# A change to a kernel

A Trainium2 kernel in raw Bass. Each change is traced through the code before it is run; then its result is given, and at the end why.

## The inputs

From the reference program:

~~~python
D_MODEL = 1024
BATCH = 1
SEQ = 256
DEPTH = 1
HEAD_DIM = 64
MIX_WIDTH = D_MODEL
WIDTH_A = MIX_WIDTH // 2
WIDTH_B = MIX_WIDTH - WIDTH_A
N_HEADS_A = WIDTH_A // HEAD_DIM
DIFF_V_DIM = 2 * HEAD_DIM
N_HEADS_B = WIDTH_B // DIFF_V_DIM
DILATED_PATTERNS = ((128, 1), (512, 4), (2048, 16))
D_FF = 2816
CONV_WIDTH = 3
NUM_BUCKETS = 32
MAX_DISTANCE = 2048
N_BIAS_HEADS = N_HEADS_A + N_HEADS_B
Q_BLOCK = 128
EPS = 1e-6
NEG = -1e30
PROJ_WIDTH = 3 * WIDTH_A + 2 * N_HEADS_B * 2 * HEAD_DIM + WIDTH_B
CTX_LEN = 256
GRID_W = 64
MIX_WIDTH_2 = D_MODEL
HY_WIDTH = MIX_WIDTH_2 // 2
HG_WIDTH = MIX_WIDTH_2 - HY_WIDTH
HG_HEADS = 4
HG_HEAD_DIM = HG_WIDTH // HG_HEADS
HY_ORDER = 2
HY_SHORT = 3
HY_BANDS = 16
HY_POS_DIM = 2 * HY_BANDS + 1
HY_FILTER_HIDDEN = 64
HY_DECAY_TARGET = 1e-2
HY_FAST_DECAY = 0.3
HY_SLOW_DECAY = 1.5
HY_WINDOW_SHIFT = 0.05
CHUNK = 64
N_EXPERTS = 16
CAPACITY_FACTOR = 2
EXPERT_FF = 2 * D_MODEL
IN_COLS = 3 * HY_WIDTH + 5 * HG_WIDTH
def setup_inputs(seed=0):
    out = dict(first_inputs(seed))
    for name, value in second_inputs(seed + 1).items():
        if name != "x":
            out[name + "_2"] = value
    return out
def setup_inputs(seed=0):
    import zlib
    import numpy as np
    out = dict(_drawn_inputs(seed))
    spreads = {}
    factors = {'norm1_g': 3.06,
     'q_norm_a': 7.298,
     'k_norm_a': 8.0,
     'q_norm_b': 6.647,
     'k_norm_b': 6.339,
     'lambda_k1': 7.873,
     'lambda_q2': 8.0,
     'lambda_k2': 8.0,
     'conv_b': 4.768,
     'ctx_2': 8.0,
     'c_ctx_2': 8.0,
     'ada_b_2': 3.243,
     'norm1_g_2': 3.586,
     'hy_conv_b_2': 8.0,
     'hy_freq1_2': 8.0,
     'hy_freq2_2': 8.0,
     'hy_norm_g_2': 6.25,
     'hg_lb_2': 8.0,
     'hg_norm_g_2': 8.0,
     'norm2_g_2': 6.467}
    for name, (base, spread) in spreads.items():
        noise = np.random.default_rng([zlib.crc32(name.encode()), seed]).standard_normal(out[name].shape)
        drawn = base * np.exp(spread * noise) if base else spread * noise
        out[name] = __import__('jax').numpy.asarray(drawn.astype(out[name].dtype))
    for name, factor in factors.items():
        out[name] = (out[name] * factor).astype(out[name].dtype)
    return out
~~~

## The kernel

This version passes the check below. Parts that the changes do not touch are left out, as marked.

~~~python
from contextlib import ExitStack
import numpy as np
import concourse.bass as bass
from concourse import mybir
F32 = mybir.dt.float32
U32 = mybir.dt.uint32
ACT = mybir.ActivationFunctionType
ALU = mybir.AluOpType
AX = mybir.AxisListType
P = 128
D = 1024
T = 256
TT = T // P
KT = D // P
# ... lines 15 to 33 left out
SQ_ID, SQ_ONE, SQ_BLK, SQ_COL, NSQ = 0, P, 2 * P, 3 * P, 3 * P + CAP
A_C, A_CCTX, A_BADA, A_G1, A_G2, A_QA, A_KA, A_QB, A_KB, A_SUB, A_C2, NA = 0, 8, 16, 64, 72, 80, 81, 82, 83, 84, 85, 93
B_ADA, B_G1, B_G2, B_HB, B_HW, B_HN, B_GN, B_B1, B_F1, B_B2, B_F2, B_LB, NB = 0, 48, 56, 64, 76, 112, 116, 117, 118, 119, 120, 121, 137
C_B, C_W0, NC_ = 0, 44, 88
D_W1, D_W2, ND = 0, 44, 88
O_A, O_B, O_SEL, NCOLS = 0, NA, NA + NB, NA + NB + 25
NCONV = NC_ + ND
WIN2 = (0, 1, 2, 3, 6, 7, 10, 11, 12, 13, 4, 5, 14, 15, 8, 9)
HY_U, Q_U, F_U, G_U, I_U = (0, 1, 2, 3, 4, 5), (6, 7), (10, 11, 12, 13), (14, 15), (8, 9)
CTX_U = F_U + I_U
NCTX = 12
GRAM_BANK = (2, 2, 2, 0, 2, 0, 2, 0, 2)
NG = len(GRAM_BANK)
NORM2_FILL = (0, 1, 2, 3, 4, 5)
# ... lines 48 to 53 stand in the diff
    "lambda": ("lam_dot", "lam_exp", "lam_row", "lam_done"),
    "hyena_norm": ("hy_inv", "hy_rstd", "y_normed", "y_turned", "hyena_done"),
    "gate_bound": ("lb_diff", "lb_exp"),
    "hgrn_norm": ("hgrn_done", "o_sq", "o_inv", "o_rstd", "o_normed", "o_turned", "hgrn_ready"),
    "router": ("logits_part", "logits_copied", "logits_done", "row_inv", "row_rstd"),
    "routing": ("router_arg", "router_exp", "affinities", "aff_turned", "places", "places_turned", "first_hot", "places_kept"),
    "final_norm": ("final_inv0", "final_rstd0", "final_inv1", "final_rstd1"),
    "ctx_norm": ("ctx_sq", "ctx_part", "ctx_sum", "ctx_inv", "ctx_rstd"),
    "filter": ("filt_windowed", "filt_abs", "filt_ready"),
}
NORMS = ("n1", "n2", "n3")
AGAIN = {"up_inputs": ("HF_done", 8), "up_sums": ("filt_summed", 2), "up_sum3": ("qk_rstd", 2), "heads_spread": ("w3_done", 8),
         "up_first": ("qk_sum", 2), "up_second": ("w3_done", 10), "up_third": ("scores_done", 16),
         "up_top": ("qk_inv", 2), "up_right": ("max_ready", 16), "up_corner": ("qk_ready", 8),
# ... lines 68 to 74 stand in the diff
        u += [("ada2", m) for m in WUP_FILL.get(i, ())]
    for i in range(FT // 2):
        u += [("wdn", i)]
        u += [("cin", CTX_U[CTX_FILL[i]])] if i in CTX_FILL else []
    u += [("ada2", m) for m in NORM3_FILL]
    u += [("win2", i) for i in WIN2]
    u += [("wout2", i) for i in range(4)]
    return u
def accumulators():
    j = [("xT", "dve")] * 4
    j += [("sin1", "dve"), ("sin2", "dve")] + [("w3", "dve")] * 4
    for i in range(12):
        j.append(("win", "act"))
# ... lines 88 to 98 left out
def constants():
    f = np.float32
    r, c = np.arange(P)[:, None], np.arange(P)[None, :]
    sq0 = np.concatenate([r == c, np.ones((P, P)), r // HD == c // HD, 1 + c[:, 0:CAP] + 0 * r], axis=1).astype(f)
# ... lines 103 to 131 left out
    win = (np.exp(-tl * deltas[None, :]) + f(0.05)).astype(f)
    sel = (np.arange(P)[:, None] == 32 * (np.arange(8) // 2)[None, :] + (np.arange(8) % 2)[None, :]).astype(f)
    sel = np.concatenate([sel, (np.arange(P)[:, None] % 32 == np.arange(NE + 1)[None, :]).astype(f)], axis=1)
    return {"k_sel": sel, "k_sq0": sq0, "k_sq": sq.transpose(1, 0, 2), "k_oh": oh, "k_cnt": cnt.astype(f),
            "k_dft": dft, "k_z": z.T, "k_win": win.reshape(P, TT, C)}
# ... lines 137 to 169 left out
def two_blocks_kernel(nc, a, out):
# ... lines 171 to 184 left out
    unit_jobs = {"win", "wout", "wup", "win2", "wout2", "wdn"}
    ctx = ExitStack()
    with ctx:
        def sb(name, shape, dt=F32):
            return ctx.enter_context(nc.sbuf_tensor(name, shape, dt))
        class Sems(dict):
            def __missing__(self, name):
                if name in CHAIN_OF:
                    return self[CHAIN_OF[name]]
                if name in AGAIN:
                    return self[AGAIN[name][0]]
                self[name] = ctx.enter_context(nc.semaphore(name))
                return self[name]
        S = Sems()
# ... lines 199 to 204 left out
        more = sb("more", [P, 4096])
        colC, colD = more[:, 0:NC_], more[:, NC_:NCONV]
# ... lines 207 to 224 left out
        ident, ones, blk = sq0[:, SQ_ID:SQ_ID + P], sq0[:, SQ_ONE:SQ_ONE + P], sq0[:, SQ_BLK:SQ_BLK + P]
# ... lines 226 to 230 left out
        dftE, t12, ohw = at(88, 2, TT, P), at(92, 512), at(94, 512)
        sinew, relw = at(64, T + 3 * 64), at(66, 12)
        zw, w1w, w2w = sinew[0:33, 0:T], sinew[0:33, T:T + 64], sinew[0:64, T + 64:T + 192]
        lamw = HR[:, 0, 0, 0:4 * HD].rearrange("p (a b) -> p a b", a=4)
        skipw = HR[:, 1, :, :]
        habs = at(32, TT, 4, C)
        qk, vnat = at(0, 8, 2, T), at(52, TT, D)
        sS, sE, sC = at(24, 2, 2, T), at(28, 2, 2, T), at(32, 2, 2, T)
        pT, oT = at(38, 2, 4, P), at(42, KT, T)
        sqq, rq = at(68, 2, 512), at(72, 2, 512)
        sqh = [at(kb, 512) for kb in (68, 70, 72, 74, 64, 66, 48, 50)]
# ... lines 242 to 247 stand in the diff
        aT, tconv = at(60, FT, T), at(0, 2, 4, T)
        masks, dft, unat = at(0, NL, P), at(16, 4, TT, P), at(24, TT, 3 * C)
        Y, y1, y2, znat, tcv = at(36, 2, TT, C), at(44, TT, C), at(48, TT, C), at(52, TT, C), at(56, 2, 2, T)
        qT, gateT, fT, U, vx, ksum = at(60, HG, T), at(64, HG, T), at(68, 2, HG, T), at(76, 2, TT, C), at(92, TT, C), at(88, HG, T)
        fC, uC, kC, vC = at(24, 2, HG, T), at(32, 2, HG, T), at(44, 2, TT, C), at(52, TT, C)
        uA, uB, Sst, AT = [at(4, HG, T), at(20, HG, T)], at(8, HG, T), at(84, 2, HG, P), at(76, TT, HG, T)
        vT = hc.rearrange("p (d h) t -> p d h t", d=2)
        ynat, ysq, osq, onat, yTg = at(88, TT, C), at(68, TT, C), at(68, TT, C), at(72, TT, C), at(88, HG, T)
        xsq, x2 = at(80, KT, T), hn.rearrange("p k t -> p (k t)").rearrange("p (t d) -> p t d", t=TT)
        Hf, If = side[:, 3 * T:3 * T + 4 * C], side[:, 3 * T + 4 * C:3 * T + 8 * C]
        EARLY = (side[:, 0:1024], side[:, 3 * T + 3 * C:3 * T + 5 * C])
# ... lines 259 to 284 left out
        MODROWS = [("ada", i) for i in range(24)] + [("ada2", i) for i in range(24)]
        def mod_rows(g):
            if g == 0:
                return X[:, 1, :], HI[:, 1, 0, :]
            return (L[:, 2, :], modrA) if g < 3 else (X[:, 1, :], modrB)
        csil = small[:, 0:8]
# ... lines 291 to 314 left out
        def again(eng, name, n):
            eng.wait_ge(S[name], AGAIN[name][1] + n)
# ... lines 317 to 336 left out
        PAIR = (more[:, :], at(32, 4096), at(48, 4096), two_slots(4), at(16, 4096), at(0, 4096), two_slots(6), at(64, 4096), two_slots(0), two_slots(2),
# ... lines 338 to 344 left out
        def pair_landed(eng, g):
            eng.wait_ge(S[f"pair{g % NPAIR}_landed"], 16 * (g // NPAIR + 1))
        def paired_rows(v, k):
            return v[:, 256 * (k // 2):256 * (k // 2) + 256].rearrange("p (m x) -> p x m", x=2)[:, k % 2, :]
        def landed(eng, n):
            eng.wait_ge(S[f"slot{n % RING}_landed"], 16 * (n // RING + 1))
# ... lines 351 to 358 left out
        UNIT_SRC = {"ada": "w_ada", "ada2": "ada_w_2", "win": "w_in", "wout": "w_out", "wup": "w_up",
# ... lines 360 to 365 left out
        def _(sp):
# ... lines 367 to 369 left out
            def expert_pair(g):
                e, q = g // NQ, g % NQ
                w, j = (w13[q % 2], q // 2) if q < NP13 else (w2, q - NP13)
                if g < LASTG:
                    sp.dma_start(PAIR[g % NPAIR], w[e, j, :, :]).then_inc(S[f"pair{g % NPAIR}_landed"], 16)
                    return
                sp.dma_start(mslot(g, 0), w[e, j, :, 0:2048]).then_inc(S[f"pair{g % NPAIR}_landed"], 16)
                for c in range(2):
                    sp.dma_start(mslot(g, 1)[:, c * D:c * D + D], w[e, j, :, 2048 + c * D:2048 + c * D + D]).then_inc(S[f"last_half{c}_landed"], 16)
            sp.dma_start(xnat[:, :, :], a["x"].rearrange("b (t p) d -> p (b t) d", p=P)).then_inc(S["x_landed"], 16)
            for n, (kind, i) in enumerate(units):
# ... lines 381 to 385 left out
                elif kind in ("ada", "ada2"):
# ... lines 387 to 392 left out
                sp.dma_start(dst, src).then_inc(S[f"slot{n % RING}_landed"], 16)
# ... lines 394 to 426 left out
            sp.dma_start(mslot(NPAIR, 1), w13[0][1, 0, :, 2048:4096]).then_inc(S[f"pair{NPAIR % NPAIR}_landed"], 16)
# ... lines 428 to 433 left out
                for n in range(2):
                    sp.wait_ge(S["out_ready"], 2 * t + n + 1)
                    sp.dma_start(out[0, t * P:t * P + P, n * 512:n * 512 + 512], outw[:, t, n * 512:n * 512 + 512]).then_inc(S["out_stored"], 16)
            sp.wait_ge(S["out_stored"], 32 * TT)
        @block.gpsimd
        def _(pool):
            def load(dst, src, name):
                pool.dma_start(dst, src).then_inc(S[name], 16)
            load(relw[0:32, :], a["rel_bias"], "small_landed")
            load(ohw[0:32, :], a["k_oh"], "small_landed")
            for i, name in enumerate(("lambda_q1", "lambda_k1", "lambda_q2", "lambda_k2")):
# ... lines 445 to 458 stand in the diff
            nc.gpsimd.tensor_copy(cond2.rearrange("p k (r c) -> p k r c", c=2), csil2.unsqueeze(2).broadcast_to([P, KT, 16, 2])
                                  ).then_inc(S["cond_repeated"], 1)
            pool.wait_ge(S["scores_done"], 16)
            def ada_load(j):
# ... lines 463 to 469 stand in the diff
                w, v = upsum[n % 3], lambda m, k: up_weights(n, m, k)
                up_landed(pool, n)
                if n >= 3:
                    again(pool, "up_second", n - 2)
                G(w[:, 0, :, :], v(1, 0), v(1, 1), ALU.add).then_inc(S["up_sums"], 1)
                again(pool, "up_sums", 3 * n + 1)
                G(w[:, 1, :, :], w[:, 0, :, :], v(0, 0), ALU.subtract).then_inc(S["up_sums"], 1)
                again(pool, "up_sums", 3 * n + 2)
                G(w[:, 3, :, :], v(0, 1), w[:, 1, :, :], ALU.subtract).then_inc(S["up_sums"], 1)
            ada_load(0)
            ada_load(1)
            pool.wait_ge(S["o_copied"], 16)
            for n in range(NUP):
                if n == 1:
                    again(pool, "up_inputs", 2)
# ... lines 485 to 491 stand in the diff
            pool.wait_ge(S["Y_ready"], 2)
            pool.wait_ge(S["second_mods"], 3)
            pool.wait_ge(S["last_gain"], 1)
            pool.dma_start(rw[:, :, :], a["p_router"]).then_inc(S["router_landed"], 16)
            for dst, src in ((gainP, gainH), (shiftP, shiftH)):
                for hh in range(2):
                    for x in range(2):
                        pool.dma_start(dst[64 * hh:64 * hh + 64, 4 * x:4 * x + 4], src[x:P:2, 4 * hh:4 * hh + 4]).then_inc(S["pairs_dealt"], 16)
            nc.gpsimd.memset(rowcol, 0.0).then_inc(S["row_column"], 1)
            pool.wait_ge(S["row_column"], 1)
            nc.gpsimd.memset(rowcol[:, NE:NE + 1], 1.0).then_inc(S["row_column"], 1)
# ... lines 503 to 511 left out
                                        aff[:, :, e].unsqueeze(3).broadcast_to([P, TT, 4, CAP]), ALU.mult).then_inc(S["gates_spread"], 1)
            reached(pool, "places_kept")
            gates_of(slice(0, 1))
            with pool.Fori(0, NE - 1) as i:
                pool.wait_ge(S["gates_turned"], i + 1)
                pool.wait_ge(S["places_spread"], i + 1)
                gates_of(bass.ds(i + 1, 1))
        @block.scalar
        def _(act):
            A = nc.scalar.activation
            def load(dst, src, name):
                act.dma_start(dst, src).then_inc(S[name], 16)
# ... lines 524 to 530 stand in the diff
                for i in range(4):
                    out_of_bank(act, last_job, i)
                    A(hn[:, 2 * i:2 * i + 2, :], hT[:, 2 * i:2 * i + 2, :], ACT.Square).then_inc(S["norm_squares"], 1)
            act.wait_ge(S["cols_landed"], 16)
            A(csil, colA[:, A_C:A_C + 8], ACT.Silu)
            A(csil2[:, :, 0], colA[:, A_C2:A_C2 + 8], ACT.Silu)
# ... lines 537 to 544 stand in the diff
                    act.wait_ge(S["mod_cols_done"], g)
                src, dst = mod_rows(g)
                A(dst, src, ACT.Copy).then_inc(S["mod_rows_copied"], 1)
            def sine(i):
                act.wait_ge(S["sin_arg"], i + 1)
                A(sint[0:64 * i + 64, 2 * i + 1, :], sint[0:64 * i + 64, 2 * i, :], ACT.Sin).then_inc(S["sin_out"], 1)
            sine(0)
            act.wait_ge(S["norm_inverse"], 1)
            A(rs[:, 2, :], rs[:, 1, :], ACT.Sqrt).then_inc(S["norm_root"], 1)
            sine(1)
            copy_mod_rows(0)
            for k in range(KT):
# ... lines 557 to 571 left out
            def raw(i, u):
                j = pos["win"][i]
                act.wait_ge(S["unit_done"], upos[("win", i)] + 1)
# ... lines 575 to 585 left out
            for i in range(12):
                if i == 5:
                    root(0)
                if i == 11:
                    root(1)
                    A(idle, ones[:, 0:1], ACT.Exp)
# ... lines 592 to 610 left out
            def context_squares(i):
                act.wait_ge(S["unit_done"], upos[("win", 11)] + 1)
# ... lines 613 to 617 left out
            for p in range(NP_ + 2):
# ... lines 619 to 629 left out
                        e.then_inc(S["exp_ready"], 1)
                if 1 <= p <= NP_:
                    q = p - 1
                    b = q % 2
                    act.wait_ge(S["inv_ready"], q + 1)
                    for i in range(2 if q < 8 else 1):
                        last = A(sC[:, b, i, :], sC[:, b, i, :], ACT.Copy, scale=rz[:, 2 * b + i:2 * b + i + 1])
                    last.then_inc(S["probs_scaled"], 1)
                if p >= 2:
                    q = p - 2
                    act.wait_ge(S["probs_turned"], q + 1)
                    if q >= 2:
# ... lines 642 to 649 stand in the diff
            for g in range(2):
                A(sqq[:, g, :], oT[:, 4 + 2 * g:6 + 2 * g, :].rearrange("p a b -> p (a b)"), ACT.Square).then_inc(S["sub_sq"], 1)
            for g in range(2):
                act.wait_ge(S["sub_inv"], g + 1)
                A(rq[:, g, :], rq[:, g, :], ACT.Sqrt).then_inc(S["sub_rstd"], 1)
            reached(act, "ctx_inv")
            A(rsc[:, :], rs[:, 1, :], ACT.Sqrt).then_inc(S["ctx_rstd"], 1)
            def norm_act(tag, last_job, shift):
                squares(last_job)
                act.wait_ge(S["norm_inverse"], NORMS.index(tag) + 1)
                A(rs[:, 2, :], rs[:, 1, :], ACT.Sqrt).then_inc(S["norm_root"], 1)
                for k in range(KT):
# ... lines 662 to 668 stand in the diff
                    again(act, "up_corner", n - 2)
                A(upkept[n % 3], L[:, pos["wup"][n] % 4, T:2 * T], ACT.Copy).then_inc(S["up_copied"], 1)
            def first_taps(n):
                i, g = UPS[n]
                j = pos["wup"][n]
                act.wait_ge(S["unit_done"], upos[("wup", i + g * (FT // 2))] + 1)
                if n >= 4:
                    act.wait_ge(S["ffn_act"], i - 1)
                for m in range(2):
                    c = 2 * (i + g * (FT // 2)) + m
                    A(tconv[:, i % 2, 2 * g + m, :], L[:, j % 4, m * T:m * T + T], ACT.Identity,
                      bias=colC[:, C_B + c:C_B + c + 1], scale=colD[:, D_W1 + c:D_W1 + c + 1]).then_inc(S["tap1"], 1)
            for s_ in range(NUP + 3):
                if s_ >= 3:
                    first_taps(s_ - 3)
                if s_ == 7:
                    copy_mod_rows(3)
# ... lines 686 to 703 left out
            for c in range(6):
                if c == 3:
                    copy_mod_rows(4)
# ... lines 707 to 721 left out
            copy_mod_rows(5)
# ... lines 723 to 790 left out
            A(idle, ones[:, 0:1], ACT.Sqrt)
# ... lines 792 to 796 left out
            A(idle, ones[:, 0:1], ACT.Exp)
# ... lines 798 to 817 left out
            A(idle, ones[:, 0:1], ACT.Sqrt)
# ... lines 819 to 826 left out
        def _(dve):
# ... lines 828 to 833 left out
            def done(ins, name):
                ins.then_inc(S[name], 1)
            dve.wait_ge(S["cols_landed"], 16)
            dve.wait_ge(S["cond_ready"], 1)
            done(V.tensor_copy(cond1a, csil.unsqueeze(2).broadcast_to([P, KT, 32])), "cond_repeated")
# ... lines 839 to 841 left out
            def sine_arg(i):
                b, f, nm = ((B_B1, B_F1, "sin1"), (B_B2, B_F2, "sin2"))[i]
                dve.wait_ge(S[nm + "_done"], 1)
                n = 64 * i + 64
                arg, kk = sint[0:n, 2 * i, :], rs[0:n, 1, :]
                done(V.tensor_scalar(arg, L[0:n, pos[nm][0] % 4, 0:T], colB[0:n, b:b + 1], colB[0:n, f:f + 1],
                                     ALU.add, ALU.mult), "lin_emptied_by_dve")
                out_of_bank(dve, nm)
                if i == 1:
                    dve.wait_ge(S["norm_root"], 1)
                link(V.tensor_scalar(kk, arg, 1.0 / TWO_PI, ROUND, ALU.mult, ALU.add))
                link(V.tensor_scalar(kk, kk, -ROUND, None, ALU.add))
                for part in (PI2_A, PI2_B, PI2_C):
# ... lines 855 to 861 stand in the diff
                    done(V.tensor_tensor(hf[:, t, q, :], L[:, pos["w3"][n] % 4, :], winw[:, t, :], ALU.mult), "lin_emptied_by_dve")
                if n0 == 4:
                    out_of_bank(dve, "w3", 7)
                    for o in range(2):
                        last = V.memset(hf[0:1, 0, 2 * o + 1, :], 0.0)
                    done(last, "filt_windowed")
                    reached(dve, "filt_windowed")
            sine_arg(0)
            V.tensor_scalar(qgain[:, 0:1], colA[:, A_QA:A_QA + 1], HD ** -0.5, None, ALU.mult)
            V.tensor_copy(qgain[:, 1:2], colA[:, A_KA:A_KA + 1])
            V.tensor_scalar(qgain[:, 2:3], colA[:, A_QB:A_QB + 1], HD ** -0.5, None, ALU.mult)
# ... lines 873 to 925 left out
                    V.tensor_tensor(h[:, o, 0, :], bank, h[:, o, 1, :], ALU.add)
                    e_, o_ = (bank, h[:, o, 1, :]) if i == 0 else (h[:, o, 1, :], bank)
                    done(V.tensor_tensor(h[:, o, 1, :], e_, o_, ALU.subtract), "lin_emptied_by_dve")
            def head_inverse(n):
                dve.wait_ge(S["qk_sum"], n + 1)
                dve.wait_ge(S["qk_raw"], 4 * n + 4)
                link(V.tensor_scalar(hinv[n], X[:, 0, :], 1.0 / HD, EPS, ALU.mult, ALU.add))
                done(V.reciprocal(hinv[n], hinv[n]), "qk_inv")
            def head_scales(n):
                again(dve, "heads_spread", n + 1)
                for u in range(4 * n, 4 * n + 4):
# ... lines 937 to 942 stand in the diff
            for i in range(2):
                last = V.tensor_tensor_reduce(lamw[0:1, 2 * i, :], lamw[0:1, 2 * i, :], lamw[0:1, 2 * i + 1, :], 1.0, 0.0,
                                              ALU.mult, ALU.add, lamr[:, i:i + 1])
            done(last, "lam_dot")
# ... lines 947 to 952 stand in the diff
            reached(dve, "lb_exp")
            link(V.tensor_tensor(lbc, bnd[:, 0:8], bnd[:, 8:16], ALU.add))
            link(V.reciprocal(lbc, lbc))
            link(V.tensor_tensor(lbc, bnd[:, 0:8], lbc, ALU.mult))
# ... lines 957 to 972 stand in the diff
            def pair_max(p):
                isb, b, t = p >= 8, p % 2, (p % 8) % 2
                x = (p % 8) // 2
                dve.wait_ge(S["scores_done"], p + 1)
                w0 = P * (1 - t)
                if p >= 2:
                    dve.wait_ge(S["exp_ready"], 2 * p - 2)
                for i in range(2):
                    h = NHA + x if isb else 2 * x + i
                    last = V.tensor_tensor_reduce(sS[:, b, i, :], X[:, 2 * b + i, 0:T], biasW[:, h, w0:w0 + T], 1.0, -3e38,
                                                  ALU.add, ALU.max, mx[:, 2 * b + i:2 * b + i + 1])
# ... lines 984 to 1072 left out
                                                      ALU.mult, ALU.add)
                    done(last, "lin_emptied_by_dve")
                    norm_partial(kind, i)
                out_of_bank(dve, kind, 3)
            residual("wout", lambda k: mod1[:, 16 + k:17 + k])
            def norm_dve(tag, g):
                dve.wait_ge(S["norm_sum"], NORMS.index(tag) + 1)
                link(V.tensor_scalar(rs[:, 0, :], X[:, 0, 0:T], 1.0 / D, EPS, ALU.mult, ALU.add))
                done(V.reciprocal(rs[:, 1, :], rs[:, 0, :]), "norm_inverse")
                dve.wait_ge(S["norm_root"], NORMS.index(tag) + 1)
                for k in range(KT):
                    done(V.scalar_tensor_tensor(hn[:, k, :], hT[:, k, :], gain[:, g, k:k + 1], rs[:, 2, :], ALU.mult, ALU.mult), "norm_scaled")
# ... lines 1085 to 1095 stand in the diff
                else:
                    done(V.scalar_tensor_tensor(asum, awide[j % 3], c_, asum, ALU.mult, ALU.add), "ada_summed")
            def up_inputs():
                B = lambda k, t: hn[:, 4 * k:4 * k + 4, t * P:t * P + P]
                dve.wait_ge(S["norm_ready"], KT + 4)
                done(V.tensor_tensor(upin[:, 0, :, :], B(0, 1), B(0, 0), ALU.subtract), "up_inputs")
                dve.wait_ge(S["norm_ready"], 2 * KT)
                again(dve, "up_inputs", 1)
                done(V.tensor_tensor(upin[:, 1, :, :], B(1, 1), upin[:, 0, :, :], ALU.subtract), "up_inputs")
                done(V.tensor_tensor(upin[:, 2, :, :], B(1, 1), B(0, 1), ALU.subtract), "up_inputs")
                again(dve, "up_inputs", 2)
                done(V.tensor_tensor(upin[:, 3, :, :], B(1, 0), upin[:, 1, :, :], ALU.subtract), "up_inputs")
# ... lines 1108 to 1114 left out
            def up_top(n):
                again(dve, "up_copied", n + 1)
                done(V.tensor_tensor(up_bank(n, 0, 0), up_bank(n, 0, 0), upkept[n % 3][:, 0:P], ALU.add), "up_top")
            def up_right(n):
                again(dve, "up_second", n + 1)
                v = uppart[:, (n % 2) * P:(n % 2) * P + P]
                link(V.tensor_tensor(v, up_bank(n, 1, 0), upkept[n % 3][:, P:T], ALU.add))
                done(V.tensor_tensor(up_bank(n, 0, 1), up_bank(n, 0, 1), v, ALU.add), "up_right")
            def up_corner(n):
                again(dve, "up_third", n + 1)
                done(V.tensor_tensor(up_bank(n, 1, 1), up_bank(n, 1, 0), upkept[n % 3][:, P:T], ALU.add), "up_corner")
            def taps(n):
# ... lines 1127 to 1132 stand in the diff
                    u_ = L[:, j % 4, m * T:m * T + T]
                    last = V.scalar_tensor_tensor(o_[:, 1:T], u_[:, 0:T - 1], colC[:, C_W0 + c:C_W0 + c + 1], o_[:, 1:T], ALU.mult, ALU.add)
                link(last)
                for m in range(2):
                    c = 2 * (i + g * (FT // 2)) + m
                    o_ = tconv[:, i % 2, 2 * g + m, :]
                    u_ = L[:, j % 4, m * T:m * T + T]
                    last = V.scalar_tensor_tensor(o_[:, 0:T - 1], u_[:, 1:T], colD[:, D_W2 + c:D_W2 + c + 1], o_[:, 0:T - 1], ALU.mult, ALU.add)
                done(last, "lin_emptied_by_dve")
            def gated(i):
                dve.wait_ge(S["gate_silu"], i + 1)
                done(V.tensor_tensor(aT[:, 2 * i:2 * i + 2, :], tconv[:, i % 2, 2:4, :], tconv[:, i % 2, 0:2, :], ALU.mult), "ffn_act")
# ... lines 1145 to 1164 left out
            for j in range(len(SUMMED)):
# ... lines 1166 to 1352 left out
            link(V.tensor_tensor_scan(run, ones[0:NE, 0:1].broadcast_to([NE, T]), sel, 0.0, ALU.mult, ALU.add))
# ... lines 1354 to 1406 left out
        def _(pe):
# ... lines 1408 to 1428 left out
            def sum_squares():
                for k in range(KT):
                    if k % 2 == 0:
                        pe.wait_ge(S["norm_squares"], k // 2 + 1)
                    last = MM(X[:, 0, 0:T], ones, hn[:, k, :], start=(k == 0), stop=(k == KT - 1))
                last.then_inc(S["norm_sum"], 1)
            def sum_partial(n):
                pe.wait_ge(S["norm_partial"], n)
                pe.wait_ge(S["norm_squares"], 4 * n + 4)
                for k in (0, KT - 2, KT - 1):
                    last = MM(X[:, 0, 0:T], ones, hn[:, k, :], start=(k == 0), stop=(k == KT - 1))
                last.then_inc(S["norm_sum"], 1)
            def normed(n):
                waited = []
                def tile(k):
                    if k not in waited:
                        waited.append(k)
                        pe.wait_ge(S["norm_ready"], n * KT + k + 1)
                    return hn[:, k, :]
                return tile
            def mod_products(m):
# ... lines 1450 to 1456 stand in the diff
                cond = (cond1a if g == 0 else cond1b if g < 3 else cond2)[:, k, :]
                for c in range(4):
                    last = MM(mod_rows(g)[0][32 * c:32 * c + 32, :], cond, slot(n)[:, c * 512:c * 512 + 512],
# ... lines 1460 to 1470 stand in the diff
                if g == 2:
                    pe.wait_ge(S["mods_ready"], 1)
                if g >= 4:
                    pe.wait_ge(S["second_mods"], g - 3)
                for h in range(4):
                    last = nc.tensor.transpose(mod_turned(g)[:, h * P:h * P + P], mod_rows(g)[1][:, h * P:h * P + P], ident)
# ... lines 1477 to 1483 stand in the diff
                    MM(aux("w3", n), parity(sint[h0:h0 + 64, 3, :], t), w3w[h0:h0 + 64, q % 2, :], start=True, stop=True).then_inc(S["w3_done"], 1)
            def filter_sums():
                pe.wait_ge(S["filt_summed"], 2)
                for o in range(2):
                    bank = aux("l1", o)
                    MM(bank, ones, habs[:, 1, o, :], start=True, stop=True).then_inc(S["l1_done"], 1)
            def filter_spectra(o):
                reached(pe, "filt_ready")
                pe.wait_ge(S["dftE_landed"], 16)
                for i in range(4):
                    MM(aux("HF", 4 * o + i), dftE[:, i // 2, i % 2, :], hsd[:, o, i % 2, i // 2, :], start=True, stop=True).then_inc(S["HF_done"], 1)
# ... lines 1495 to 1514 left out
            def sum_heads(n):
                pe.wait_ge(S["lin_emptied_by_act"], emptied[pos["win"][3 if n == 0 else 9]][1])
# ... lines 1517 to 1519 left out
                for q in range(4):
                    last = MM(X[32 * q:32 * q + 32, 0, :], two, sqh[4 * n + q], start=True, stop=True, skip_group_check=True)
# ... lines 1522 to 1529 left out
            mod_products(0)
            pe.wait_ge(S["sin_out"], 1)
            MM(aux("sin2")[:, 0:T], w2w, sint[0:64, 1, :], start=True, stop=True).then_inc(S["sin2_done"], 1)
            for m in range(1, 8):
                mod_products(m)
# ... lines 1535 to 1540 left out
            for i in range(12):
                if i in (4, 5, 10, 11):
                    tokens("win", i, pos["win"][i], hn, 0)
# ... lines 1544 to 1547 left out
                    tokens("win", i, pos["win"][i], hn, 1)
                else:
                    features("win", i, pos["win"][i], h1)
# ... lines 1551 to 1560 left out
                if i == 3:
                    reached(pe, "lam_row")
                    MM(aux("lam")[:, 0:1], ones[0:1, :], lamr[:, 1:2], start=True, stop=True).then_inc(S["lam_done"], 1)
# ... lines 1564 to 1584 left out
            def pv(p):
# ... lines 1586 to 1588 left out
                    pe.wait_ge(S["o_copied"], p)
                if isb:
                    for kt in range(TT):
                        last = MM(PVB, vnat[:, kt, C + x * P:C + x * P + P], pT[:, b, kt, :], start=(kt == 0), stop=(kt == 1), skip_group_check=True)
                else:
                    for i in range(2):
                        for kt in range(TT):
                            last = MM(PVB[HD * i:HD * i + HD, :], vnat[:, kt, (2 * x + i) * HD:(2 * x + i) * HD + HD], pT[:, b, 2 * i + kt, :],
                                      start=(kt == 0), stop=(kt == 1), skip_group_check=True)
                last.then_inc(S["pv_done"], 1)
            pe.wait_ge(S["qk_ready"], 8)
# ... lines 1600 to 1612 stand in the diff
                    mod_columns(1)
                if p >= 1:
                    pv(p - 1)
                if p == 15:
                    mod_columns(2)
            def norm_sums():
                for g in range(2):
                    pe.wait_ge(S["sub_sq"], g + 1)
                    MM(X[:, g, :], ones, sqq[:, g, :], start=True, stop=True).then_inc(S["sub_sum"], 1)
                reached(pe, "ctx_part")
                MM(X[:, 2, 0:T], ones, rs[:, 0, :], start=True, stop=True).then_inc(S["ctx_sum"], 1)
            pe.wait_ge(S["probs_copied"], 16)
            pe.wait_ge(S["o_copied"], 16)
            pe.wait_ge(S["mods_ready"], 2)
            for ks in (range(4), range(4, KT)):
                for i in range(4):
# ... lines 1629 to 1632 left out
                    for m in range(2):
                        for k in ks:
                            if i == 0 and m == 0 and k in (4, 6):
                                pe.wait_ge(S["sub_ready"], (k - 2) // 2)
                            last = MM(L[:, j % 4, m * T:m * T + T], w[:, k, m * P:m * P + P], oT[:, k, :],
                                      start=(k == 0 and m == 0), stop=(k == KT - 1), skip_group_check=True)
# ... lines 1639 to 1642 left out
            for m in NORM2_FILL[:2]:
                mod_products(24 + m)
            sum_partial(1)
            for m in NORM2_FILL[2:]:
                mod_products(24 + m)
            h2 = normed(1)
            def up_product(out, w, x, first=False):
                for k in range(4):
                    last = MM(out, w[:, k, :], x(k), start=(first and k == 0), stop=True, skip_group_check=True)
# ... lines 1652 to 1698 left out
            for s_ in range(NUP + 2):
# ... lines 1700 to 1719 left out
                if s_ in (3, 5):
                    mod_products(24 + WUP_FILL[(s_ - 3) // 2][0])
# ... lines 1722 to 1737 left out
            def down(i, kk, m):
                w = slot(upos[("wdn", i)]).rearrange("p (k n) -> p k n", k=2)
                return MM(L[:, pos["wdn"][m // 2] % 4, (m % 2) * T:(m % 2) * T + T], w[:, kk, m * P:m * P + P], aT[:, 2 * i + kk, :],
                          start=(i == 0 and kk == 0 and m % 2 == 0), stop=(i == FT // 2 - 1 and kk == 1), skip_group_check=True)
            for i in range(FT // 2 - 2):
# ... lines 1743 to 1750 left out
                if i == 3:
                    mod_fold(4)
# ... lines 1753 to 1773 left out
            mod_fold(5)
            for m in NORM3_FILL:
                mod_products(24 + m)
# ... lines 1777 to 1892 left out
            def wout2_part(i, ks):
# ... lines 1894 to 1897 left out
                for m in range(2):
                    for k in ks:
                        last = MM(L[:, j % 4, m * T:m * T + T], w[:, k, m * P:m * P + P], yTh[:, k, :] if k < HG else yTg[:, k - HG, :],
                                  start=(k == 0 and m == 0), stop=(k == KT - 1), skip_group_check=True)
# ... lines 1902 to 1913 left out
            def router_part(i):
                out_of_bank(pe, "wout2", i)
                def quarter(g, w, v):
                    return MM(X[32 * g:32 * g + 32, 1, 0:T], w, v, start=(i == 0), stop=(i == 3), skip_group_check=True)
# ... lines 1918 to 1924 left out
            def token_major(n):
                lin_free(pe, pos["xnat"][n])
                out_of_bank(pe, "wout2", 2 * (n % 2) + 1)
                for q in range(4):
                    t, k = n // 2, 4 * (n % 2) + q
                    last = MM(XB[n][:, q * P:q * P + P], hT[:, k, t * P:t * P + P], ident, start=(q == 0), stop=True, skip_group_check=True)
# ... lines 1931 to 1933 left out
            MM(BIASB, ones, bsb, start=True, stop=True).then_inc(S["bias_done"], 1)
# ... lines 1935 to 1953 left out
            for part in range(2):
                pe.wait_ge(S["ranked"], 1 + 2 * part)
                for k in range(4 * part, 4 * part + 4):
                    h0 = HD * (k // 4)
                    last = MM(X[h0:h0 + HD, 2, (k % 4) * P:(k % 4) * P + P], ones[:, 0:HD], dg[:, k, :], start=True, stop=True)
# ... lines 1959 to 1964 left out
            def expert_pick(e):
                for t in range(TT):
                    for q in range(4):
                        last = MM(PICKB[CAP * q:CAP * q + CAP, :], ohx[:, t, :], x2[:, t, T * q:T * q + T], start=(t == 0), stop=(t == TT - 1),
                                  skip_group_check=True)
# ... lines 1970 to 1998 left out
            def expert_down(e, g0):
# ... lines 2000 to 2004 left out
                for u in range(16, EU):
# ... lines 2006 to 2009 left out
                    for c in range(2):
                        if g == LASTG and x == 1:
                            pe.wait_ge(S[f"last_half{c}_landed"], 16)
# ... lines 2013 to 2020 left out
            def expert_scatter(e):
                pe.wait_ge(S["expert_gates"], e + 1)
                pe.wait_ge(S["expert_y"], e + 1)
                for t in range(TT):
                    for n in range(2):
                        h0 = HD * n
                        MM(XB[2 * t + n], ge[h0:h0 + HD, t, :], ys[h0:h0 + HD, :], start=False, stop=True, skip_group_check=True
# ... lines 2028 to 2041 left out
INPUTS = ["x", "c", "w_ada", "b_ada", "norm1_g", "w_in", "q_norm_a", "k_norm_a", "q_norm_b", "k_norm_b", "rel_bias",
# ... lines 2043 to 2047 left out
def kernel(**inputs):
# ... lines 2049 to 2057 left out
    laid = [("p_cols", cols), ("p_conv", conv), ("p_router", router_rows(inputs["router_w_2"])), ("p_sine", sine), ("p_third", third),
# ... lines 2059 to 2069 left out
~~~

## The check

Each version is built for the chip and then run in the instruction-level simulator with its race detector on. The run must end, and the outputs must be finite and agree with the reference within bounds. A version can fail by a data race, a semaphore race, a deadlock, NaN or inf, wrong values, a read of memory that it has not written, or a refusal by the build. The simulator fills memory that was never written with NaN and refuses most reads of bytes that still belong to an earlier tile. The race detector takes semaphore waits and drains, with what follows from them, as order. Queue order serves between TensorE's matmuls and transposes, except in the row-tile case below; on another engine it does not order a compute instruction's write after an earlier compute instruction's read, whatever the distance. It also counts as data races, when nothing orders them, two engines on one PSUM bank and 32-partition quadrant, reads included; two matmuls from different row tiles of one tiling mode into one bank and quadrant; and two Pool instructions in which different Q7 cores both read or both write the same 16 partitions, the cores being counted from each operand's start partition. A wait on an engine's compute instruction covers its earlier compute instructions. Most reads of SBUF or PSUM bytes last written under another tensor's name are refused, padding included.

## Change 1, to the kernel above

~~~diff
--- before.py
+++ after.py
@@ -48,6 +48,9 @@
 WUP_FILL = {0: (6,), 1: (7,)}
 SUMMED = (8, 9, 10, 11, 12, 13, 14, 15, 16, 17, 18, 19, 20, 21, 22)
 WDN_SUMMED = 2
+FIRST_SUMMED = (8, 9, 10, 11, 12, 13, 14, 15)
+NFS = len(FIRST_SUMMED)
+ATT_FILL = {1: 16, 3: 17, 5: 18, 7: 19, 9: 20, 11: 21, 12: 22, 13: 23}
 CTX_FILL = {1: 1, 2: 2, 3: 3, 5: 4, 6: 5}
 NORM3_FILL = (23,)
 CHAINS = {
@@ -68,7 +71,7 @@
          "up_copied": ("qk_raw", 8), "ada2_landed": ("counts_landed", 16)}
 CHAIN_OF = {step: chain for chain, steps in CHAINS.items() for step in steps}
 def units_of():
-    u = [("ada", i) for i in range(8)] + [("win", i) for i in range(12)] + [("ada", i) for i in range(8, 24)]
+    u = [("ada", i) for i in range(8)] + [("win", i) for i in range(12)] + [("ada", i) for i in range(16, 24)]
     u += [("wout", i) for i in range(4)] + [("ada2", m) for m in NORM2_FILL]
     for i in range(FT // 2):
         u += [("wup", i)] + ([("cin", CTX_U[0])] if i == FT // 2 - 1 else []) + [("wup", FT // 2 + i)]
@@ -242,6 +245,7 @@
         hinv = (at(76, 512), at(16, 512))
         each, eachc = at(18, P), at(18.5, 2)
         modrA, modrB = at(60, 512), at(40, 512)
+        awide1, asum1 = more[:, 0:2048], more[:, 2048:4096]
         awide, asum = (at(8, 2048), at(16, 2048), at(0, 2048)), at(82, 2048)
         cond1a, cond1b, cond2 = HI[:, 1, 1, 0:256].rearrange("p (k r) -> p k r", k=KT), at(94, KT, 32), at(92, KT, 32)
         rsc = at(95, T)
@@ -445,14 +449,25 @@
                 load(lamw[0:1, i, :], a[name], "small_landed")
             load(skipw[0:1, :, :], a["hy_bias_2"], "small_landed")
             pool.wait_ge(S["slot7_landed"], 16)
+            def first_load(j):
+                if j:
+                    pool.wait_ge(S["ada_summed"], j)
+                q, k = FIRST_SUMMED[j] // KT, FIRST_SUMMED[j] % KT
+                load(awide1, a["w_ada"][0, k * P:k * P + P, 2048 * q:2048 * q + 2048], "ada0_landed")
+            first_load(0)
             load(hc[:, :, :], a["p_ctx"], "ctx_landed")
             load(dftE[:, :, :, :], a["k_dft"][:, 0:2, :, :], "dftE_landed")
             load(cntW[:, :], a["k_cnt"], "counts_landed")
+            first_load(1)
             reached(pool, "filt_abs")
             G = nc.gpsimd.tensor_tensor
             G(habs[:, 0, :, :], habs[:, 0, :, :], habs[:, 1, :, :], ALU.add).then_inc(S["filt_summed"], 1)
             pool.wait_ge(S["filt_summed"], 1)
             G(habs[:, 1, 0:2, :], habs[:, 0, 0:4:2, :], habs[:, 0, 1:4:2, :], ALU.add).then_inc(S["filt_summed"], 1)
+            for j in range(2, NFS):
+                first_load(j)
+            pool.wait_ge(S["ada_summed"], NFS)
+            load(more[:, 0:NCONV], a["p_conv"], "ada1_landed")
             pool.wait_ge(S["rel_stored"], 16)
             pool.wait_ge(S["cond_ready"], 1)
             nc.gpsimd.tensor_copy(cond1b, csil.unsqueeze(2).broadcast_to([P, KT, 32])).then_inc(S["cond_repeated"], 1)
@@ -463,7 +478,7 @@
                 if j == 2:
                     pool.wait_ge(S["ffn_act"], FT // 2)
                 if j >= 3:
-                    pool.wait_ge(S["ada_summed"], j - 2)
+                    pool.wait_ge(S["ada_summed"], NFS + j - 2)
                 q, k = SUMMED[j] // KT, SUMMED[j] % KT
                 pool.dma_start(awide[j % 3], a["ada_w_2"][0, k * P:k * P + P, 2048 * q:2048 * q + 2048]).then_inc(S[f"ada{j % 3}_landed"], 16)
             def up_sums(n):
@@ -485,7 +500,7 @@
                 up_sums(n)
             for j in range(2, len(SUMMED)):
                 ada_load(j)
-            pool.wait_ge(S["ada_summed"], len(SUMMED))
+            pool.wait_ge(S["ada_summed"], NFS + len(SUMMED))
             pool.wait_ge(S["ffn_act"], FT // 2)
             pool.dma_start(masks[:, :, :], a["k_sq"]).then_inc(S["masks_landed"], 16)
             pool.dma_start(dft[:, :, :, :], a["k_dft"]).then_inc(S["dft_landed"], 16)
@@ -524,7 +539,6 @@
             load(sq0[:, :], a["k_sq0"], "sq0_landed")
             load(cols[:, :], a["p_cols"], "cols_landed")
             load(sinew[:, :], a["p_sine"], "sine_landed")
-            load(more[:, 0:NCONV], a["p_conv"], "filter_landed")
             load(w3w[:, :, :], a["p_third"], "filter_landed")
             load(winw[:, :, :], a["k_win"], "filter_landed")
             def squares(last_job):
@@ -537,8 +551,8 @@
             A(csil2[:, :, 1], colA[:, A_CCTX:A_CCTX + 8], ACT.Silu).then_inc(S["cond_ready"], 1)
             squares("xT")
             def copy_mod_rows(g):
-                if g == 4:
-                    act.wait_ge(S["ada_folded"], 1)
+                if g in (1, 4):
+                    act.wait_ge(S["ada_folded"], 1 if g == 1 else 2)
                 else:
                     act.wait_ge(S["unit_done"], upos[MODROWS[8 * g + 7]] + 1)
                 if g >= 1:
@@ -642,8 +656,8 @@
                         act.wait_ge(S["pv_done"], q - 1)
                     n = 4 if q < 8 else 2
                     A(pT[:, q % 2, 0:n, :].rearrange("p a b -> p (a b)"), PTB[:, 0:n * P], ACT.Copy).then_inc(S["probs_copied"], 1)
-                if p in (6, 15):
-                    copy_mod_rows(1 if p == 6 else 2)
+                if p in (0, 15):
+                    copy_mod_rows(1 if p == 0 else 2)
                 if 10 <= p < 14:
                     context_squares(p - 10)
             act.wait_ge(S["o_copied"], 16)
@@ -662,7 +676,7 @@
                     act.wait_ge(S["norm_scaled"], NORMS.index(tag) * KT + k + 1)
                     A(hn[:, k, :], hn[:, k, :], ACT.Identity, bias=shift(k)).then_inc(S["norm_ready"], 1)
             norm_act("n2", "wout", lambda k: mod1[:, 24 + k:25 + k])
-            act.wait_ge(S["filter_landed"], 48)
+            act.wait_ge(S["ada1_landed"], 16)
             def up_copied(n):
                 again(act, "up_first", n + 1)
                 if n >= 3:
@@ -855,7 +869,7 @@
                     link(V.scalar_tensor_tensor(arg, kk, -part, arg, ALU.mult, ALU.add))
                 done(V.tensor_scalar(arg, arg, PI_F32, -PI_F32, ALU.min, ALU.max), "sin_arg")
             def window(n0):
-                dve.wait_ge(S["filter_landed"], 48)
+                dve.wait_ge(S["filter_landed"], 32)
                 for n in range(n0, n0 + 4):
                     t, q = n // 4, n % 4
                     dve.wait_ge(S["w3_done"], n + 1)
@@ -937,6 +951,14 @@
                     g = (u // 2) % 4
                     v = qk[:, u, :, :].rearrange("p m t -> p (m t)")
                     done(V.scalar_tensor_tensor(v, v, qgain[:, g:g + 1], X[:, u % 4, :], ALU.mult, ALU.mult), "qk_ready")
+            def first_sum(j):
+                dve.wait_ge(S["ada0_landed"], 16 * (j + 1))
+                if j == 0:
+                    dve.wait_ge(S["cond_ready"], 1)
+                    done(V.tensor_scalar(asum1, awide1, csil[:, 0:1], None, ALU.mult), "ada_summed")
+                else:
+                    dve.wait_ge(S["ada_summed"], j)
+                    done(V.scalar_tensor_tensor(asum1, awide1, csil[:, j:j + 1], asum1, ALU.mult, ALU.add), "ada_summed")
             dve.wait_ge(S["rel_done"], 1)
             done(V.tensor_copy(t12[0:12, :], L[0:12, pos["rel"][0] % 4, :]), "lin_emptied_by_dve")
             dve.wait_ge(S["small_landed"], 16 * 7)
@@ -947,6 +969,7 @@
             link(V.tensor_tensor(lbc, bnd[:, 0:8], bnd[:, 8:16], ALU.max))
             V.tensor_tensor(bnd[:, 0:8], bnd[:, 0:8], lbc, ALU.subtract)
             done(V.tensor_tensor(bnd[:, 8:16], bnd[:, 8:16], lbc, ALU.subtract), "lb_diff")
+            first_sum(0)
             reached(dve, "lam_exp")
             link(V.tensor_tensor(lamr[:, 0:1], lamr[:, 2:3], lamr[:, 3:4], ALU.subtract))
             done(V.tensor_scalar(lamr[:, 1:2], lamr[:, 0:1], LAMBDA_INIT, -1.0, ALU.add, ALU.mult), "lam_row")
@@ -957,16 +980,23 @@
             link(V.tensor_scalar(omc, lbc, -1.0, 1.0, ALU.mult, ALU.add))
             V.tensor_scalar(ksc, omc, P ** -0.5, None, ALU.mult)
             done(V.tensor_scalar(nksc, omc, -(P ** -0.5), None, ALU.mult), "bounds_ready")
+            first_sum(1)
             invert_sums()
             reached(dve, "lam_done")
             done(V.tensor_copy(neglam, L[:, pos["lam"][0] % 4, 0:1]), "lin_emptied_by_dve")
+            first_sum(2)
             normalise_filters()
             link(V.tensor_reduce(eachc, ident.rearrange("p (q h c) -> p h q c", q=4, h=2)[:, :, :, 0], AX.X, ALU.add))
             link(V.tensor_copy(each.rearrange("p (h c) -> p h c", h=2), eachc.unsqueeze(2).broadcast_to([P, 2, HD])))
+            first_sum(3)
             head_inverse(0)
+            first_sum(4)
             head_scales(0)
             filter_halves(0)
+            first_sum(5)
             filter_halves(1)
+            first_sum(6)
+            first_sum(7)
             head_inverse(1)
             unmask_bias()
             head_scales(1)
@@ -1085,11 +1115,11 @@
             norm_dve("n2", 1)
             def ada_sum(j):
                 k = SUMMED[j] % KT
-                dve.wait_ge(S[f"ada{j % 3}_landed"], 16 * (j // 3 + 1) + (AGAIN["ada2_landed"][1] if j % 3 == 2 else 0))
+                dve.wait_ge(S[f"ada{j % 3}_landed"], 16 * (j // 3 + 1) + (16 * NFS, 16, AGAIN["ada2_landed"][1])[j % 3])
                 if j:
-                    dve.wait_ge(S["ada_summed"], j)
+                    dve.wait_ge(S["ada_summed"], NFS + j)
                 if k == 0 and j:
-                    dve.wait_ge(S["ada_folded"], 1)
+                    dve.wait_ge(S["ada_folded"], 2)
                 c_ = csil2[:, k, 0:1]
                 if k == 0:
                     done(V.tensor_scalar(asum, awide[j % 3], c_, None, ALU.mult), "ada_summed")
@@ -1127,6 +1157,8 @@
                 i, g = UPS[n]
                 j = pos["wup"][n]
                 dve.wait_ge(S["tap1"], 2 * n + 2)
+                if n == 0:
+                    dve.wait_ge(S["ada1_landed"], 16)
                 for m in range(2):
                     c = 2 * (i + g * (FT // 2)) + m
                     o_ = tconv[:, i % 2, 2 * g + m, :]
@@ -1450,7 +1482,7 @@
                 g, k = m // KT, m % KT
                 n = upos[MODROWS[m]]
                 landed(pe, n)
-                if m in (0, 8):
+                if m in (0, 16):
                     pe.wait_ge(S["cond_repeated"], 1 if m == 0 else 3)
                 if k == 0 and g >= 1:
                     pe.wait_ge(S["mod_rows_copied"], g)
@@ -1460,11 +1492,11 @@
                               start=(k == 0), stop=(k == KT - 1), skip_group_check=True)
                 last.then_inc(S["unit_done"], 1)
             def mod_fold(g):
-                pe.wait_ge(S["ada_summed"], KT if g == 4 else len(SUMMED))
+                pe.wait_ge(S["ada_summed"], {1: NFS, 4: NFS + KT, 5: NFS + len(SUMMED)}[g])
                 pe.wait_ge(S["mod_rows_copied"], g)
                 for c in range(4):
-                    last = MM(mod_rows(g)[0][32 * c:32 * c + 32, :], ones[:, 0:32], asum[:, c * 512:c * 512 + 512],
-                              start=True, stop=(g == 4), skip_group_check=True)
+                    last = MM(mod_rows(g)[0][32 * c:32 * c + 32, :], ones[:, 0:32], (asum1 if g == 1 else asum)[:, c * 512:c * 512 + 512],
+                              start=True, stop=(g != 5), skip_group_check=True)
                 last.then_inc(S["ada_folded"], 1)
             def mod_columns(g):
                 pe.wait_ge(S["mod_rows_copied"], g + 1)
@@ -1477,7 +1509,7 @@
                 last.then_inc(S["mod_cols_done"], 1)
             def third_layer(n0, count):
                 pe.wait_ge(S["sin_out"], 2)
-                pe.wait_ge(S["filter_landed"], 48)
+                pe.wait_ge(S["filter_landed"], 32)
                 for n in range(n0, n0 + count):
                     t, q = n // 4, n % 4
                     h0 = 64 * (q // 2)
@@ -1600,13 +1632,12 @@
             scores(0)
             scores(1)
             pe.wait_ge(S["lin_emptied_by_act"], emptied[pos["win"][11]][1])
-            mod_products(8)
-            mod_products(9)
+            mod_fold(1)
             for p in range(17):
                 if p + 2 < 16:
                     scores(p + 2)
-                if p < 14:
-                    mod_products(10 + p)
+                if p in ATT_FILL:
+                    mod_products(ATT_FILL[p])
                 if p < 16:
                     turn_probs(p)
                 if p == 8:
~~~

### Trace

1. Hunks in order.
- Constants: `FIRST_SUMMED` = 8..15, `NFS` = 8, and `ATT_FILL` mapping eight attention trips to mod units 16..23.
- `units_of`: ada units 8..15 leave the SP ring.
- Aliases: `awide1` = more[:, 0:2048] and `asum1` = more[:, 2048:4096].
- Pool: `first_load` (on `ada0_landed`), the p_conv load moved here (on `ada1_landed`), and `ada_summed` waits raised by NFS.
- ACT: p_conv load removed, `copy_mod_rows(1)` moved to p == 0 on `ada_folded`, and a wait `ada1_landed` >= 16 after the n2 norm.
- DVE: `filter_landed` 48 becomes 32, `first_sum(0..7)` added, `ada_sum` thresholds shifted, and taps(0) waits `ada1_landed` >= 16.
- PE: cond wait at m = 16, `mod_fold(1)` replaces units 8 and 9, and fills follow `ATT_FILL`.

2. Slices. j = 0 gives q = 8 // 8 = 1, k = 0; j = 3 gives q = 1, k = 3; j = 7 gives q = 1, k = 7. So columns 2048:4096 of w_ada are covered, rows 0..1023. `csil[:, j:j+1]` has k = j. The fold with `ones[:, 0:32]` sums partitions over four 512-column parts, into row tiles of the output at 0/32/64/96, as the products for group 1 did. The arithmetic agrees.

3. `awide1` reuse. Pool load 1 waits `ada_summed` >= 1, raised by the DVE instruction that read load 0, which itself waited `ada0_landed` >= 16. Load 4 waits 4; load 7 waits 7. Each load is therefore issued only after the previous one has landed and been read. `asum1` is updated in place, and `dve.wait_ge(S["ada_summed"], j)` orders each read after the previous write. The p_conv load writes more[:, 0:NCONV] after `ada_summed` >= 8, so it follows the last read of `awide1`. The expert pair in `more` is much later; its SP guard is left out.

4. Does Pool block DVE? Pool `first_load(1)` needs first_sum(0), which sits after `lb_diff` and before the `lam_exp` step. The small loads it needs precede it on Pool. Then Pool raises `filt_summed` to 2. DVE first_sum(1) needs only load 1, and `invert_sums` comes afterwards, when Pool can already have done the filter sums. first_sum(2) needs load 2, whose wait is `ada_summed` >= 2, met by first_sum(1). For j = 7 the wait is 7, met by first_sum(6). No cycle appears in the printed lines.

5. Does the earlier fold hang? PE `mod_fold(1)` waits `ada_summed` >= 8 and `mod_rows_copied` >= 1. DVE issues first_sum(7) before head_inverse(1) and head_scales(1), and PE waited `qk_ready` >= 8 before scores, so eight sums are done. ACT at p = 0 waits `ada_folded` >= 1, which PE raises before its loop. PE p = 1 runs m = 16, k = 0, which waits `mod_rows_copied` >= 2, given by ACT p = 0. m = 23 runs at p = 13; `mod_columns(1)` at p = 8 precedes ACT's copy 2 at p = 15. The order closes. `ada_folded` goes 1, 2, 3; g = 4 waits 2, and the DVE guard on `asum` waits 2.

6. cond1b. m = 16 waits `cond_repeated` >= 3: DVE's one, Pool's cond1b and cond2. Pool reaches both after `ada_summed` >= 8 and before its `scores_done` wait of 16, so PE at p = 1 is served without needing that wait.

7. `ada0_landed`. Eight first loads bring it to 128, all seen by DVE. `ada_load(0)` is issued after Pool waited `ada_summed` >= 8, and `ada_sum(0)` waits 16 + 16*8 = 144. j = 3 waits 32 + 128 = 160; its load waits `ada_summed` >= 9, which is ada_sum(0). No two are in flight together.

8. `ada1_landed`. The same question: is p_conv known to have landed before the next increment source is issued? Pool does `load(more[:, 0:NCONV], a["p_conv"], "ada1_landed")`, then waits `rel_stored`, `cond_ready`, runs two copies, waits `scores_done` >= 16, and issues `ada_load(0)` and `ada_load(1)`. For j = 1 neither `if j == 2` nor `if j >= 3` applies, so there is no wait. `ada_load(1)` adds 16 to S["ada1_landed"].

9. Who could have observed p_conv by then? The printed waits on `ada1_landed` are ACT's `act.wait_ge(S["ada1_landed"], 16)` after norm_act("n2"), DVE's in taps(0), and those of `ada_sum`, the first being `ada_sum(1)` at 16 + 16 = 32. ACT's comes after attention and the wout projection. None of these precedes the last scores, whose completion lets Pool issue `ada_load(1)`. `scores_done`, `rel_stored`, `cond_ready` and the `ada_summed` wait (before p_conv is issued) carry nothing about it.

10. So both DMAs can be in flight, 32 increments are possible in total, and a wait for 16 can be met by all of `ada_load(1)`, or by a mixture of the engines' partial increments. Does one Pool queue order them? The Trainium skill's DMA page says DMAs on the same queue are not ordered in completion, and warns that two in flight on one semaphore let a wait pass before the first has landed. The queue thus closes nothing. The old code waited for `filter_landed` 48, the full total of its three loads, which has no such ambiguity.

11. Consequence: ACT's first_taps reads colC and colD (`C_B`, `D_W1`) after the 16 wait, and DVE's taps read `C_W0` and `D_W2`. Neither has certain order after p_conv's write. DVE's 32 in ada_sum(1) is the full total and is sound. By contrast `ada2_landed`, sharing `counts_landed`, puts its first ada load behind `ffn_act` >= FT // 2, far later.

12. Remaining: `filter_landed` 32 matches the two loads left, p_third and k_win. `modrA` at(60) is written earlier, at ACT p = 0; vnat covers 52..60, so it does not overlap. Its other former users are in lines left out. Ring positions follow from `units`.

13. Weighing: sums, folds and deadlock order hold up. The fault is structural and present on every schedule: ACT's wait for `ada1_landed` >= 16 can be met by either p_conv or `ada_load(1)`. The unordered coefficient read is its consequence, so a semaphore race is expected as the first report, ahead of a data race on `more`. In timing p_conv would normally land far earlier, so values would likely be right; the race detector is what should refuse it.

Verdict before the run: it fails with a semaphore race (chance of passing: 10 in 100).

### Result

The version failed with a semaphore race.

~~~text
SemaphoreRace: Activation (I-1236) waits for semaphore $149 ada1_landed >= 16, which can be met by Pool (I-681) (incremented it to 16) and also by Pool (I-688) (incremented it to 32): on hardware the wait may pass after either.
~~~

## Trying a fix

Steps 8 to 10 found it: Activation I-1236 waits for `ada1_landed` >= 16, which Pool I-681 (the p_conv load, to 16) or I-688 (`ada_load(1)`, to 32) can meet. Pool has to see 16 before issuing the latter, which also covers DVE's wait.

~~~diff
--- before.py
+++ after.py
@@ -493,4 +493,5 @@
                 G(w[:, 3, :, :], v(0, 1), w[:, 1, :, :], ALU.subtract).then_inc(S["up_sums"], 1)
             ada_load(0)
+            pool.wait_ge(S["ada1_landed"], 16)
             ada_load(1)
             pool.wait_ge(S["o_copied"], 16)
~~~

The second increment now follows the full count of p_conv, so both waits for 16 prove that load. `ada_sum(1)` still needs 32, and load 4 follows it through `ada_summed`. The added wait needs only a DMA that Pool has already issued, so it closes no cycle, and it takes no further semaphore. The remaining risk is a fault behind this first report, in left-out guards of the ring, of `more` or of the early write to `modrA`. Chance of passing: 84 in 100.

The patched version passed the check.

The pass confirms that Pool's wait removes the reported race and that no second fault lay behind it in the simulator; the patched version was not run on a chip. It cures the fault. It gives up only the overlap of the p_conv load with `ada_load(1)` and the Pool work queued behind the wait; all of the change stays.

## Why change 1 failed

The rule that decides the case is that a wait for a count is safe from an increment it does not count when that increment is ordered after the wait, or after the increments that it does count. It is how the simulator's race detector judges semaphores. Before the change, p_conv counted on `filter_landed`, whose waiters asked for the full 48.

A chip is exposed as well, since `first_taps` could read `colC` and `colD` before p_conv lands; likely rare, as attention runs between the loads. Not run on a chip.

The trace in hindsight. Steps 8 to 10 decided it, and the result names the ACT wait first, as step 13 ranked it. Recounts hold: 8 × 16 = 128, then 144 and 160 on `ada0_landed`; 16 + 16 = 32 for `ada_sum(1)`. One wording is false: step 2 calls the four output slices at 0/32/64/96 row tiles, but an output's start partition selects the column tile, and the fold contracts over all 128 partitions. The arithmetic and the verdict do not rest on it.

The pass of the patched version bears out steps 3 to 7 for the simulator: no deadlock, and sums and folds that agree with the reference. Step 12's `modrA` lifetime and step 3's SP guard for `more` rested partly on left-out lines; that pass reports no race there.

To carry over. When a DMA load is moved onto a semaphore that later loads also raise, and a wait asks for less than the full total of the loads, check that each later load is issued after the wait on the first load, or after the first load's full count has been seen. Another engine may see it, as DVE does for `ada0_landed`, where Pool follows through `ada_summed`; a place on the same queue does not give that order.
